# A change to a kernel

A Trainium2 kernel in Tile. Each change is traced through the code before it is run; then its result is given, and at the end why.

## The inputs

From the reference program:

~~~python
D_MODEL = 2048
BATCH = 1
SEQ = 256
DEPTH = 1
N_META = 16
HEAD_DIM = 64
RWKV_HEADS = 16
RWKV_WIDTH = RWKV_HEADS * HEAD_DIM
FOX_HEADS = 16
FOX_WIDTH = FOX_HEADS * HEAD_DIM
DECAY_LORA = 96
AAA_LORA = 96
GATE_LORA = 256
D_FF = -(-8 * D_MODEL // (3 * 256)) * 256
Q_BLOCK = 128
RMS_EPS = 1e-6
GN_EPS = 64e-5
ATTN_SCALE = HEAD_DIM ** -0.5
RWKV_SPLITS = (RWKV_WIDTH, 2 * RWKV_WIDTH, 3 * RWKV_WIDTH,
               3 * RWKV_WIDTH + DECAY_LORA, 3 * RWKV_WIDTH + DECAY_LORA + AAA_LORA)
RWKV_COLS = 3 * RWKV_WIDTH + DECAY_LORA + AAA_LORA + GATE_LORA
FOX_SPLITS = (FOX_WIDTH, 2 * FOX_WIDTH, 3 * FOX_WIDTH)
FOX_COLS = 3 * FOX_WIDTH + FOX_HEADS
N_IN = RWKV_COLS + FOX_COLS + 2 * D_MODEL
F32 = jnp.float32
HYENA_WIDTH = 1024
CONV_WIDTH = 3
FILTER_EMB_DIM = 33
FILTER_HIDDEN = 64
DECAY_TARGET = 1e-2
FAST_DECAY_PCT = 0.3
SLOW_DECAY_PCT = 1.5
DECAY_SHIFT = 0.05
N_HEADS = 8
QK_NOPE_DIM = 128
QK_ROPE_DIM = 64
V_HEAD_DIM = 128
Q_LORA_RANK = 512
def setup_inputs(seed=0):
    out = dict(first_inputs(seed))
    for name, value in second_inputs(seed + 1).items():
        if name != "x":
            out[name + "_2"] = value
    return out
def setup_inputs(seed=0):
    import zlib
    import numpy as np
    out = dict(_drawn_inputs(seed))
    spreads = {}
    factors = {'rwkv_w2': 4.346,
     'rwkv_a0': 2.86,
     'rwkv_k_k': 20.358,
     'rwkv_gn_b': 6.341,
     'fox_q_norm_g': 5.404,
     'fox_k_norm_g': 3.992,
     'hyena_conv_b_2': 3.141,
     'filt_b1_2': 3.743,
     'filt_b2_2': 3.249,
     'ffn_conv_b_2': 5.384,
     'rwkv_gn_w': 2.736,
     'q_norm_gain_2': 2.67}
    for name, (base, spread) in spreads.items():
        noise = np.random.default_rng([zlib.crc32(name.encode()), seed]).standard_normal(out[name].shape)
        drawn = base * np.exp(spread * noise) if base else spread * noise
        out[name] = __import__('jax').numpy.asarray(drawn.astype(out[name].dtype))
    for name, factor in factors.items():
        out[name] = (out[name] * factor).astype(out[name].dtype)
    return out
~~~

## The kernel

This version passes the check below. Parts that the changes do not touch are left out, as marked.

~~~python
import math
from contextlib import ExitStack
import numpy as np
import concourse.bacc as bacc
import concourse.bass as bass
import concourse.tile as tile
from concourse import mybir
from concourse.bass_utils import run_bass_kernel_spmd
F32 = mybir.dt.float32
F32R = mybir.dt.float32r
AF = mybir.ActivationFunctionType
ALU = mybir.AluOpType
AX = mybir.AxisListType
PSUM = bass.MemoryType.PSUM
P = 128
D = 2048
KT = D // P
S = 256
NM = 16
T = S + NM
PAD = 48
L = PAD + T
NC5 = L // 64
HID = 5632
HT = HID // P
C0 = math.exp(-0.5)
BIG = 1e30
PIECE = 8
ROOM = PIECE * (P + 16)
def col_layout():
    names = [
        ("n1", 16), ("n2", 16), ("pre", 16), ("post", 16), ("ffn", 16), ("postf", 16),
        ("mu_k", 8), ("mu_v", 8), ("mu_r", 8), ("mu_wf", 1), ("mu_ad", 1), ("mu_gd", 2),
        ("w0", 8), ("a0", 8), ("k_k", 8), ("k_a", 8), ("r_k", 8), ("gn_w", 8), ("gn_b", 8),
        ("qg", 1), ("kg", 1), ("fb", 1),
        ("cw", 72), ("cb", 24), ("hb", 8), ("qng", 4), ("kvg", 2), ("hog", 8), ("aog", 8),
        ("fcw", 132), ("fcb", 44), ("f_b1", 1), ("f_f1", 1), ("f_b2", 1), ("f_f2", 1),
    ]
    at, pos = {}, 0
    for n, w in names:
        at[n] = (pos, w)
# ... lines 42 to 48 stand in the diff
    for j in range(9):
        if j < 8:
            out += [("k", j), ("v", j), ("r", j)]
        if j:
            out += [("fk", j - 1), ("fq", j - 1), ("fv", j - 1)]
        for _ in range(GATES_PER_PAIR[j]):
            out.append(("g", g))
# ... lines 56 to 58 left out
    at, pos = {}, 0
    for n, w in names:
        at[n] = (pos, w)
        pos += w
    return at, pos
CON, NCON = layout([("ident", 128), ("ones", 128), ("bo", 128), ("i64", 64), ("z30", 30), ("eps", 2)])
CRW, NCRW = layout([("gmask", 128), ("lev", 5 * 64), ("scan", L)])
CFX, NCFX = layout([("caus", 2 * T)])
CML, NCML = layout([("perm", 128), ("cos", S), ("sin", S)])
CHY, NCHY = layout([("dft", 2 * 512), ("idft", 4 * S)])
CFI, NCFI = layout([("zpos", S), ("win", 2 * 1024)])
def shape_constants():
# ... lines 71 to 80 left out
    con = pack(CON, NCON, ident=np.eye(P), ones=np.ones((P, P)),
               bo=half[:, None] == half[None, :], i64=np.concatenate([np.eye(64)] * 2), z30=z30,
# ... lines 83 to 88 left out
    sc = np.ones((P, L))
    sc[:, ::64] = 0.0
    crw = pack(CRW, NCRW, gmask=np.concatenate([g, g]), lev=np.concatenate([lv, lv]), scan=sc)
    ca = [np.where(np.arange(T)[None, :] > p[:, None] + NM + P * b, BIG, 0.0) for b in range(2)]
# ... lines 93 to 121 left out
    return {"con": con, "crw": crw, "cfx": cfx, "cml": cml, "chy": chy, "cfi": cfi}
class Builder:
# ... lines 124 to 129 left out
    def pool(self, ctx, name, bufs=1, space=None, side=None, reuse="tile"):
        kw = {"reuse_waits": reuse}
        if space is not None:
            kw["space"] = space
        if side is not None:
            kw["side"] = side
        return ctx.enter_context(self.tc.tile_pool(name=name, bufs=bufs, **kw))
    def tl(self, pool, shape, tag, dt=F32, bufs=None):
        self.n += 1
        kw = {} if bufs is None else {"bufs": bufs}
        return pool.tile(list(shape), dt, tag=tag, name=f"{tag}_{self.n}", **kw)
    def ps(self, tag, shape=(P, 512)):
        self.n += 1
        return self.psum[tag].tile([P, 512], F32, tag=tag, name=f"ps{tag}_{self.n}")
    def col(self, n, i=0):
        s, w = COLS[n]
        assert i < w
        return self.cols[:, s + i : s + i + 1]
    def con(self, n, rows=P):
        s, w = CON[n]
        return self.cons[:rows, s : s + w]
# ... lines 151 to 153 left out
    def split(self, src, hi, lo):
        self.nc.scalar.copy(hi, src)
        self.nc.vector.tensor_tensor(out=lo, in0=src, in1=hi.bitcast(F32), op=ALU.subtract)
    def weights(self, src, kt, pools=None, size=PIECE, tag="w", off=0, pitch=P):
# ... lines 158 to 160 left out
        if pools:
            wh, wl = (self.tl(p, [P, size, P], tag + q, F32R) for p, q in ((phi, "h"), (plo, "l")))
        else:
            wh, wl = (self.tl(p, [P, ROOM], tag + q, F32R) for p, q in ((phi, "h"), (plo, "l")))
            at = 0 if pitch > P else off
            wh, wl = (x[:, at : at + size * pitch].rearrange("p (k c) -> p k c", k=size) for x in (wh, wl))
            wh, wl = (x[:, :, off - at : off - at + P] for x in (wh, wl))
        with self.tc.high_priority(offset=2000):
            self.lastw = nc.sync.dma_start(out=w[:, :kt], in_=src)
            self.split(w[:, :kt], wh[:, :kt], wl[:, :kt])
        return wh, wl
    def mm3(self, out, wh, wl, xh, xl, start, stop):
# ... lines 173 to 179 stand in the diff
            o = off(i) if callable(off) else off
            wh, wl = self.weights(w[i], PIECE, off=(o + 16) % 64 if i in away else o, pitch=pitch)
            for k in range(PIECE):
                yield wh[:, k], wl[:, k]
# ... lines 184 to 190 stand in the diff
            for ps, tok in zip(out, toks):
                wh, wl = next(st)
                self.mm3(ps, wh, wl, xh[:, k, tok], xl[:, k, tok], k == 0, k == kt - 1)
    def bank(self):
        self.nbank += 1
        return self.ps(self.banks[self.nbank % len(self.banks)])[:, :S]
    def gained(self, src, gain, hi, lo):
        self.last = self.nc.scalar.activation(out=hi, in_=src, func=AF.Copy, scale=gain)
        self.nc.vector.scalar_tensor_tensor(out=lo, in0=src, scalar=gain, in1=hi.bitcast(F32), op0=ALU.mult, op1=ALU.subtract)
    def sumsq(self, acc, src, first):
        nc = self.nc
        if first:
            nc.scalar.activation(out=acc, in_=src, func=AF.Square)
            return
        if id(acc) in self.pending:
            nc.gpsimd.tensor_tensor(out=acc, in0=acc, in1=self.pending[id(acc)], op=ALU.add)
        sq = self.tl(self.small, [P, S], "ssq", bufs=2)
        nc.scalar.activation(out=sq, in_=src, func=AF.Square)
        self.pending[id(acc)] = sq
    def total(self, acc, n=S):
        ps = self.ps("c")[:, :n]
        last = self.pending.pop(id(acc), None)
        self.nc.tensor.matmul(ps, lhsT=self.con("ones"), rhs=acc, start=True, stop=last is None)
        if last is not None:
            self.nc.tensor.matmul(ps, lhsT=self.con("ones"), rhs=last, start=False, stop=True)
        return ps
    def squares(self, out, src):
        nc = self.nc
        def add(a, b, n):
            nc.vector.tensor_tensor(out=out[:, a : a + n], in0=out[:, a : a + n], in1=out[:, b : b + n], op=ALU.add)
        for k in range(0, KT, 4):
            nc.scalar.activation(out=out[:, k : k + 4], in_=src[:, k : k + 4], func=AF.Square)
            if k:
# ... lines 224 to 236 stand in the diff
    def rstd(self, out, ss, n, scale, eps, floor=None, pool=None, warm=None):
        nc = self.nc
        v = self.tl(pool or self.small, [P, L if pool is None else n], "rs_v")[:, :n]
        r = self.tl(pool or self.small, [P, L if pool is None else n], "rs_r")[:, :n]
        q = self.tl(pool or self.small, [P, L if pool is None else n], "rs_q")[:, :n]
        if floor is None:
            at = (1e-6, 64e-5).index(eps)
            nc.scalar.activation(out=r, in_=ss, func=AF.Abs_reciprocal_sqrt, scale=scale, bias=self.con("eps")[:, at : at + 1])
            nc.vector.tensor_scalar(out=v, in0=ss, scalar1=scale, scalar2=eps, op0=ALU.mult, op1=ALU.add)
# ... lines 246 to 249 left out
        for x in (r, r, r, q, q, q) if warm is not None else ():
            nc.tensor.matmul(warm, lhsT=self.con("ones"), rhs=x, start=True, stop=True)
        nc.vector.scalar_tensor_tensor(out=q, in0=q, scalar=-0.5, in1=v, op0=ALU.mult, op1=ALU.mult)
        nc.vector.scalar_tensor_tensor(out=out, in0=q, scalar=1.5, in1=r, op0=ALU.add, op1=ALU.mult)
    def run(self):
        nc, tc, a, ctx = self.nc, self.tc, self.a, self.ctx
        g = self.g = self.pool(ctx, "g")
        self.small = self.pool(ctx, "small", 1)
        self.cols = self.tl(g, [P, NCOLS], "cols")
        self.cons = self.tl(g, [P, NCON], "con")
        nc.scalar.dma_start(out=self.cols[:, :KT], in_=a["cols"][:, :KT])
# ... lines 261 to 266 stand in the diff
        real = slice(NM, T)
        al = slice(0, S)
        spill = nc.dram_tensor("spill_h", (P, KT, S), F32, kind="Internal").ap()
        spill2 = nc.dram_tensor("spill_h2", (P, KT, S), F32, kind="Internal").ap()
        with ExitStack() as right:
            with ExitStack() as pa:
# ... lines 273 to 286 left out
            with ExitStack() as pb:
                xp = self.pool(pb, "x2")
                xh = self.tl(xp, [P, KT, S], "x2h", F32R)
                xl = self.tl(xp, [P, KT, S], "x2l", F32R)
                st = self.stream("w_o", 32, (15, 19, 23))
                for i in range(KT):
                    ps = self.bank()
                    self.dense(ps, st, KT, mh, ml, al)
                    self.residual(i, ps, "n2", xh, xl)
                    next(filters, None)
# ... lines 297 to 304 left out
                self.phase_glu(xh, xl, hh, hl)
            with ExitStack() as pc:
                xp = self.pool(pc, "x3")
                xh = self.tl(xp, [P, KT, S], "x3h", F32R)
                xl = self.tl(xp, [P, KT, S], "x3l", F32R)
                st = self.stream("w_down", 32, (1, 3, 7))
                for i in range(KT):
                    ps = self.bank()
                    self.dense(ps, st, HT, hh, hl, al)
                    self.residual(i, ps, "pre", xh, xl)
# ... lines 315 to 324 left out
                self.phase_mix(xh, xl, ys, rs)
            with ExitStack() as pe:
                xp = self.pool(pe, "x4")
                xh = self.tl(xp, [P, KT, S], "x4h", F32R)
                xl = self.tl(xp, [P, KT, S], "x4l", F32R)
# ... lines 330 to 333 left out
                bring, mix = self.phase_out(pf, ys, rs, xh, xl)
# ... lines 335 to 339 left out
                self.phase_conv_glu(xh, xl, hh, hl, bring, mix, spill2, pf)
# ... lines 341 to 344 left out
    def residual(self, i, ps, gain, xh, xl):
        h = self.h[:, i]
        self.nc.vector.tensor_tensor(out=h, in0=ps, in1=h, op=ALU.add)
        self.sumsq(self.acc, h, i == 0)
        self.gained(h, self.col(gain, i), xh[:, i], xl[:, i])
    def fox_setup(self, pr):
        nc, a = self.nc, self.a
        w = self.pfx = self.pool(pr, "pf")
        self.pfx2 = self.pool(pr, "pf2", 2)
        cfx = self.tl(w, [P, NCFX], "cfx")
        with self.tc.issue_after(self.last.ins):
            nc.scalar.dma_start(out=cfx, in_=a["cfx"])
        self.caus = cfx.rearrange("p (b t) -> p b t", b=2)
        self.qgs = self.tl(w, [P, 1], "qgs")
        nc.vector.tensor_scalar(out=self.qgs, in0=self.col("qg"), scalar1=-0.125, scalar2=None, op0=ALU.mult)
    def forget_gates(self):
        nc, w = self.nc, self.pfx
        e, one = (self.tl(w, [P, T], n)[:32] for n in ("fk", "fq"))
        x = self.logf
        nc.vector.memset(one, 1.0)
        nc.vector.tensor_scalar(out=x, in0=x, scalar1=self.col("fb")[:32], scalar2=None, op0=ALU.add)
        nc.scalar.activation(out=e, in_=x, func=AF.Abs)
        nc.scalar.activation(out=e, in_=e, func=AF.Exp, scale=-1.0)
        nc.scalar.activation(out=e, in_=e, func=AF.Ln, bias=self.con("ones")[:32, :1])
        nc.vector.scalar_tensor_tensor(out=x, in0=x, scalar=0.0, in1=e, op0=ALU.min, op1=ALU.subtract)
        nc.vector.tensor_tensor_scan(out=e, data0=one, data1=x, initial=0.0, op0=ALU.mult, op1=ALU.add)
        self.cum = self.tl(w, [P, T], "fcum", F32R)
        self.oh = self.tl(w, [P, 16], "foh", F32R)
        for i in (0, 64):
            nc.scalar.copy(self.cum[i : i + 32], e)
            nc.vector.tensor_tensor(out=self.cum[i + 32 : i + 64], in0=e, in1=self.cum[:32].bitcast(F32), op=ALU.subtract)
            for k in (i, i + 32):
# ... lines 377 to 388 stand in the diff
        nc.tensor.transpose(ps[:, 1], v[:, 128:256], ident)
        nc.tensor.transpose(ps[:16, 2], v[:, 256:272], ident)
# ... lines 391 to 400 stand in the diff
                nc.tensor.matmul(ps, lhsT=sel, rhs=self.cum[hs], start=True, stop=False)
                nc.tensor.matmul(ps[:, :n], lhsT=qn[hs, 128 * b : 128 * b + 128], rhs=kn[hs, :n], start=False, stop=True)
                sc = self.tl(w2, [P, T], "fsc")[:, :n]
                mx = self.tl(w2, [P, 1], "fmx")
# ... lines 405 to 410 stand in the diff
                    nc.tensor.transpose(ps[:16, 2], sc[:, 128:144], ident)
                    nc.scalar.copy(pt[:, 0], ps[:, 0])
                else:
                    nc.tensor.transpose(ps[:, 1], sc[:, 128:256], ident)
# ... lines 415 to 440 stand in the diff
        nc.scalar.activation(out=sc, in_=sc, func=AF.Exp, scale=sign, bias=mx, accum_out=sm)
        nc.vector.reciprocal(out=sm, in_=sm)
        nc.vector.tensor_scalar(out=sc, in0=sc, scalar1=sm, scalar2=None, op0=ALU.mult)
    def phase_merge(self, pa, mh, ml, filters):
        nc, a = self.nc, self.a
        al = slice(0, S)
        w = self.pool(pa, "pmgy")
        w2 = self.pool(pa, "pmg", 2)
        ys = []
        for n, sp in (("ya", self.sp_ya), ("yb", self.sp_yb)):
            yh, yl = (self.tl(w, [P, 8, S], n + q, F32R) for q in "hl")
            ys.append((sp, yh, yl))
# ... lines 453 to 458 left out
        st = self.stream("w_ab", 48, (1, 3))
        self.banks = "dac"
        for i in range(KT):
            if i >= 8:
                k = 2 * (i - 8)
                with self.tc.issue_after(self.last.ins):
                    nc.scalar.dma_start(out=self.h[:, k : k + 2], in_=a["xT"][:, k : k + 2, NM:T])
            g = self.tl(w2, [P, 2, S], "gates")
            nc.scalar.dma_start(out=g, in_=self.sp_g[2 * i : 2 * i + 2].rearrange("j p s -> p j s"))
            for q in range(2):
                ps = self.bank()
                self.dense(ps, st, 8, *ys[q][1:], al)
                nc.vector.scalar_tensor_tensor(out=g[:, q], in0=g[:, q], scalar=1.0, in1=ps, op0=ALU.add, op1=ALU.mult)
            m = self.tl(w2, [P, S], "merged")
            nc.vector.tensor_tensor(out=m, in0=g[:, 0], in1=g[:, 1], op=ALU.add)
            self.gained(m, 0.5, mh[:, i], ml[:, i])
            if i == 2:
                with self.tc.issue_after(self.last.ins):
                    next(filters)
            elif i > 2:
                next(filters, None)
    def phase_glu(self, xh, xl, hh, hl):
        nc, a = self.nc, self.a
        al = slice(0, S)
        R = self.R[:, :S]
        with ExitStack() as c:
            w2 = self.pool(c, "pglu", 2)
            st = self.stream("w_gu", 48, (2, 6))
            for i in range(HT):
                ps = self.bank()
                self.dense(ps, st, KT, xh, xl, al)
# ... lines 490 to 492 left out
                ps = self.bank()
                self.dense(ps, st, KT, xh, xl, al)
# ... lines 495 to 498 left out
    def conv3(self, ps, taps, bias, R, w2, tag):
# ... lines 500 to 505 left out
        nc.vector.tensor_scalar(out=c, in0=p[:, 1 : S + 1], scalar1=taps[1], scalar2=bias, op0=ALU.mult, op1=ALU.add)
        nc.vector.scalar_tensor_tensor(out=c, in0=p[:, 0:S], scalar=taps[0], in1=c, op0=ALU.mult, op1=ALU.add)
        nc.vector.scalar_tensor_tensor(out=c, in0=p[:, 2 : S + 2], scalar=taps[2], in1=c, op0=ALU.mult, op1=ALU.add)
        return c
    def phase_mix(self, xh, xl, ys, rs):
# ... lines 511 to 513 left out
        with ExitStack() as c:
# ... lines 515 to 557 left out
            qn, kn, qr = (self.tl(w, [P, n, S], t) for n, t in ((8, "mqn"), (8, "mkn"), (4, "mqr")))
            vt = self.tl(w, [P, 2, 1024], "mvt")
# ... lines 560 to 573 left out
            for q in range(2):
                wh, wl = self.weights(a["w_v2"][q], PIECE)
                wh, wl = (x.rearrange("p (k x) c -> p k (x c)", k=2) for x in (wh, wl))
# ... lines 577 to 587 left out
            for h in range(8):
                hs = slice(64 * (h % 2), 64 * (h % 2) + 64)
# ... lines 590 to 596 left out
                sc = self.tl(w2, [P, 2, S], "msc")
# ... lines 598 to 604 left out
                        nc.tensor.transpose(pT[:, s_, b], sc[:, b, 128 * s_ : 128 * s_ + 128], self.con("ident"))
                pt = self.tl(w, [P, NCML], "cml")[:, : 4 * P].rearrange("p (s b x) -> p s b x", s=2, b=2)
# ... lines 607 to 618 left out
        for hi, lo, at in jobs:
# ... lines 620 to 626 left out
        w2 = self.pool(c, "pfl2", 2, side="right")
# ... lines 628 to 652 left out
        ps = self.ps("b")[:64, :S]
        nc.tensor.matmul(ps, lhsT=fw[:33, 0:64], rhs=cfi[:33, 0:S], start=True, stop=True)
        h1 = sine(ps, self.col("f_b1"), self.col("f_f1"), "s1")
        ps = self.ps("b")[:64, :S]
        nc.tensor.matmul(ps, lhsT=fw[:, 64:128], rhs=h1, start=True, stop=True)
# ... lines 658 to 698 left out
    def hyena(self, w, w2, inproj, ys, acc):
# ... lines 700 to 703 left out
        st = {}
# ... lines 705 to 708 left out
        def step(j):
# ... lines 710 to 719 left out
                nc.tensor.transpose(ps[:, b], u[:, 128 * b : 128 * b + 128], self.con("ident"))
# ... lines 721 to 728 left out
            for f in range(2):
# ... lines 730 to 737 left out
                t1, t2 = (self.tl(w2, [P, S], n) for n in ("hp1", "hp2"))
# ... lines 739 to 742 left out
                t1, t2 = (self.tl(w2, [P, S], n) for n in ("hp1", "hp2"))
# ... lines 744 to 759 left out
    def phase_out(self, pf, ys, rs, xh, xl):
# ... lines 761 to 763 left out
        st = self.stream("w_out2", 32, (2, 6, 13, 17))
# ... lines 765 to 786 left out
    def phase_conv_glu(self, xh, xl, hh, hl, bring, mix, spill, pf):
# ... lines 788 to 790 left out
        with ExitStack() as c:
            st = self.stream("w_up2", 48, (16, 20))
# ... lines 793 to 818 left out
    def phase_last(self, pg, hh, hl, spill):
# ... lines 820 to 824 left out
        gain = self.tl(w, [P, D], "gain")
# ... lines 826 to 833 left out
                nc.tensor.transpose(ps[:, P * i : P * i + P], h[:, 4 * c + i, P * b : P * b + P], self.con("ident"))
            nc.scalar.copy(hT[:, b, 512 * c : 512 * c + 512], ps)
        for g in range(4):
            gs = slice(512 * g, 512 * g + 512)
            ps = [self.ps("a"), self.ps("d")]
            for i in range(HT // 2):
                wh, wl = (x.rearrange("p (k x) c -> p k (x c)", k=2) for x in self.weights(a["w_down2"][22 * g + i], PIECE, off=48))
# ... lines 841 to 857 left out
        for g in range(4):
            for b in range(2):
                gs = slice(512 * g, 512 * g + 512)
# ... lines 861 to 863 left out
    def phase_x(self, pa):
# ... lines 865 to 867 left out
        self.xh = self.tl(px, [P, KT, T], "xh", F32R)
        self.xl = self.tl(px, [P, KT, T], "xl", F32R)
        with ExitStack() as ph:
# ... lines 871 to 888 left out
            for _ in at:
                next(self.order)
            with self.tc.issue_after(self.last.ins):
                nc.scalar.dma_start(out=self.cons, in_=a["con"])
# ... lines 893 to 895 left out
            nc.tensor.matmul(ss[:, :T], lhsT=self.con("ones"), rhs=xt[:, 0], start=True, stop=True)
            self.rstd(self.R, ss[:, :T], T, 1.0 / D, 1e-6)
    def proj(self, kind, j, t0):
        assert next(self.order) == (kind, j)
        ps = self.ps("d")[:, : T - t0]
        self.dense(ps, self.win, KT, self.xh, self.xl, slice(t0, T))
        return ps
    def lerp(self, ps, mu, t0, t1, out):
        nc = self.nc
        p = self.tl(self.prw2, [P, T + 2], "p")
        d = self.tl(self.prw, [P, T], "lerp_d")
        if t0 == 0:
            nc.gpsimd.memset(p[:, 0:1], 0.0)
        nc.vector.tensor_tensor(out=p[:, 1 + t0 : 1 + T], in0=ps, in1=self.R[:, t0:T], op=ALU.mult)
        n = T - t1
        nc.vector.tensor_tensor(out=d[:, :n], in0=p[:, t1:T], in1=p[:, t1 + 1 : T + 1], op=ALU.subtract)
        nc.vector.scalar_tensor_tensor(out=out, in0=d[:, :n], scalar=mu, in1=p[:, t1 + 1 : T + 1],
                                       op0=ALU.mult, op1=ALU.add)
    def phase_heads(self):
# ... lines 915 to 918 left out
        with ExitStack() as pr:
# ... lines 920 to 923 left out
            self.psm = self.pool(pr, "psm", 1)
            crw = self.tl(w, [P, NCRW], "crw")
            with self.tc.issue_after(self.last.ins):
# ... lines 927 to 932 left out
            self.per = []
            for i in range(2):
                d = {n: self.tl(w, [P, m], f"{n}{i}") for n, m in (("kz", L), ("zv", 64 + L), ("zr", L))}
                nc.gpsimd.memset(d["zv"][:, : 64 + PAD], 0.0)
                nc.gpsimd.memset(d["zr"][:, :64], 0.0)
                nc.gpsimd.memset(d["kz"][:, :PAD], 0.0)
                self.per.append(d)
            self.sg, self.av = (self.tl(w, [P, L], n) for n in ("sg", "av"))
            for x in (self.sg, self.av):
                nc.gpsimd.memset(x[:, :PAD], 0.0)
# ... lines 943 to 945 left out
            z = self.tl(w, [P, L], "sq")[:, :T]
            self.lerp(first[0], self.col("mu_wf"), 0, 0, z)
            nc.vector.tensor_copy(self.logf, z[:32])
            th = self.tl(w, [P, L], "t1")[:, :T]
            nc.scalar.activation(out=th, in_=z, func=AF.Tanh)
            self.split(th, self.twh, self.twl)
            z = self.tl(w, [P, L], "sq")[:, :T]
            self.lerp(first[1], self.col("mu_ad"), 0, 0, z)
            self.split(z, self.adh, self.adl)
            self.bo, self.bm = (self.tl(wx, [P, P], n, F32R) for n in ("bo", "bm"))
# ... lines 956 to 972 stand in the diff
            z = self.tl(w, [P, L], "sq")[:, :T]
            self.lerp(self.first[2 + i], self.col("mu_gd", i), 14, 16, z[:, :S])
            th = self.tl(w, [P, L], "t1")[:, :T]
            nc.scalar.activation(out=th[:, :S], in_=z[:, :S], func=AF.Tanh, scale=0.5)
            nc.vector.tensor_scalar(out=th[:, :S], in0=th[:, :S], scalar1=0.5, scalar2=0.5, op0=ALU.mult, op1=ALU.add)
            self.split(th[:, :S], self.gdh[:, i], self.gdl[:, i])
    def gate(self):
        nc, i = self.nc, self.ngate
        self.ngate += 1
        ps = self.proj("g", i, NM)
        t = self.acc
# ... lines 984 to 999 stand in the diff
            self.mm3(ps, lh[:, i], ll[:, i], xh, xl, True, True)
            nc.scalar.activation(out=out[:, PAD:], in_=ps, func=AF.Tanh, scale=0.5, bias=self.half[:, 8 * i + j : 8 * i + j + 1])
            nc.vector.tensor_scalar(out=out[:, PAD:], in0=out[:, PAD:], scalar1=0.5, scalar2=0.5, op0=ALU.mult, op1=ALU.add)
        cc = self.tl(w, [P, 2, L], "cc")
        nc.vector.tensor_tensor_scan(out=cc[:, 0], data0=self.crw("scan"), data1=sg, initial=0.0, op0=ALU.mult, op1=ALU.add)
        nc.vector.tensor_tensor(out=cc[:, 1], in0=cc[:, 0], in1=sg, op=ALU.subtract)
        ee = self.tl(w, [P, 2, L], "ee")
        ep = self.tl(w, [P, L], "ep")
        nc.scalar.activation(out=ee, in_=cc, func=AF.Exp, scale=-C0)
# ... lines 1009 to 1019 stand in the diff
        t1 = self.tl(w, [P, L], "t1")
        kf = self.tl(w, [P, L], "kf")
        nc.vector.tensor_tensor(out=t1, in0=kk, in1=av, op=ALU.mult)
        nc.vector.tensor_tensor(out=bk[:, :, 0], in0=c64(t1), in1=c64(ep), op=ALU.mult)
        nc.vector.tensor_scalar(out=t1, in0=av, scalar1=1.0, scalar2=self.col("k_a", j), op0=ALU.subtract, op1=ALU.mult)
        nc.vector.scalar_tensor_tensor(out=kf, in0=t1, scalar=1.0, in1=z, op0=ALU.add, op1=ALU.mult)
        nc.vector.tensor_tensor(out=bk[:, :, 1], in0=c64(kf), in1=c64(ep), op=ALU.mult)
# ... lines 1027 to 1053 stand in the diff
        nc.gpsimd.tensor_copy(ed, ee[:, 0].rearrange("p (c t) -> p c t", t=64)[:, :, 63])
# ... lines 1055 to 1070 stand in the diff
            nc.gpsimd.tensor_tensor(out=m[:, c0:], in0=lt[:, c0:], in1=lev[:, i].unsqueeze(1).broadcast_to([P, NC5 - c0, 64]), op=ALU.mult)
            return m
        eye = self.con("i64").unsqueeze(1)
        hss = (slice(0, 64), slice(64, 128))
        xt = self.tl(w2, [P, NC5, 64], "xt")
        nc.vector.tensor_tensor(out=xt, in0=level(0), in1=eye.broadcast_to([P, NC5, 64]), op=ALU.add)
        pv = lambda: self.ps("a")[:, : NC5 * 64].rearrange("p (c t) -> p c t", c=NC5)
        flat = lambda x: x.rearrange("p c t -> p (c t)")
        xn = self.tl(w, [P, NC5, 64], "xn")
        nc.vector.transpose(flat(xn), flat(xt))
        xf = self.tl(w2, [P, NC5, 64], "xtf")
        for lv in range(1, 5):
# ... lines 1083 to 1094 stand in the diff
                    nc.tensor.matmul(ps[hs, c], lhsT=pp[hs, c], rhs=xt[hs, c], start=True, stop=True)
            xn = self.tl(w, [P, NC5, 64], "xn")
            nc.vector.transpose(flat(xn)[:, 64 * c0 :], flat(ps)[:, 64 * c0 :])
            if lv < 4:
                xt = self.tl(w2, [P, NC5, 64], "xt")
                nc.scalar.copy(xt[:, c0:], ps[:, c0:])
            else:
# ... lines 1102 to 1107 stand in the diff
            for h in (0, 64):
                nc.tensor.matmul(ps[h + 32 : h + 64, c], lhsT=lt[h : h + 32, c + 1, 32:64], rhs=xn[h : h + 32, c + 1, 0:32],
# ... lines 1110 to 1115 stand in the diff
                nc.tensor.matmul(ps[h : h + 32, c], lhsT=y5[h + 32 : h + 64, c], rhs=xf[h + 32 : h + 64, c + 1, 32:64],
                                 start=True, stop=True, tile_position=(h + 32, h))
# ... lines 1118 to 1138 stand in the diff
                    nc.tensor.matmul(ps[hs, :64], lhsT=bt[:, c, hs], rhs=uv[:, c, hs], start=True, stop=True)
                sn = self.tl(w2, [P, 64], "st")
                if c == 0:
# ... lines 1142 to 1168 stand in the diff
        nc.vector.tensor_tensor(out=yc, in0=yc, in1=ps, op=ALU.mult)
        nc.scalar.dma_start(out=self.sp_ya[j], in_=yc)
def tiles_of(w):
    k, m = w.shape
    return np.ascontiguousarray(w.reshape(k // P, P, m // P, P).transpose(2, 1, 0, 3))
def stream_of(blocks):
# ... lines 1175 to 1180 left out
def host(i):
# ... lines 1182 to 1189 left out
    fq, fk, fv, fl = w[:, 3520:4544], w[:, 4544:5568], w[:, 5568:6592], w[:, 6592:6608]
    ga, gb = w[:, 6608:8656], w[:, 8656:]
    blk = lambda m, j: m[:, P * j : P * j + P]
    parts = {"wf": np.concatenate([padcols(fl, 0, 16), wd], 1), "ad": padcols(ad, 0, 32), "gd": gd, "k": k, "v": v,
             "r": r, "fk": fk, "fq": fq, "fv": fv}
# ... lines 1195 to 1199 left out
    w2 = np.pad(f("rwkv_w2")[0], ((32, 0), (0, 0)))
# ... lines 1201 to 1203 left out
    pairs = lambda m: blocks_of(m).reshape(2, HT, KT, P, P).swapaxes(0, 1).reshape(-1, KT, P, P)
    out["w_ab"] = plain(np.concatenate([f("w_branch_a")[0], f("w_branch_b")[0]], 0))
    out["w_o"] = plain(f("w_o")[0])
    out["w_gu"] = stream_of(pairs(f("w_gate_up")[0]))
    out["w_down"] = plain(f("w_down")[0])
    w = f("w_in_2")[0]
    x0, x1, vv = w[:, :1024], w[:, 1024:2048], w[:, 2048:3072]
    kpe = w[:, 3840:]
    order = [w[:, 3072:3840], kpe, kpe]
    for j in range(8):
        order += [blk(x1, j), blk(vv, j), blk(x0, j)]
# ... lines 1215 to 1224 left out
    out["w_up2"] = side(pairs(f("w_up_2")[0]), 6)
# ... lines 1226 to 1231 left out
    def put(n, v, at=0):
# ... lines 1233 to 1274 left out
~~~

## The check

Each version is built for the chip and then run in the instruction-level simulator with its race detector on. The run must end, and the outputs must be finite and agree with the reference within bounds. A version can fail by a data race, a semaphore race, a deadlock, NaN or inf, wrong values, a read of memory that it has not written, or a refusal by the build. The simulator fills memory that was never written with NaN and refuses most reads of bytes that still belong to an earlier tile. Tile gives a tile its slot at its first write; tiles of one tag take their slots in the order in which the code first writes them, while other ready work may be reordered; a deadlock over slots is found when the kernel is built.

## Change 1, to the kernel above

~~~diff
--- before.py
+++ after.py
@@ -42,7 +42,7 @@
         pos += w
     return at, pos
 COLS, NCOLS = col_layout()
-GATES_PER_PAIR = (2, 0, 2, 3, 3, 2, 2, 2, 0)
+GATES_PER_PAIR = (5, 2, 3, 2, 3, 2, 3, 5, 0)
 def in_order():
     out = [("wf", 0), ("ad", 0), ("gd", 0), ("gd", 1)]
     g = 0
@@ -173,7 +173,7 @@
         nc = self.nc
         nc.tensor.matmul(out, lhsT=wh, rhs=xh, start=start, stop=False)
         nc.tensor.matmul(out, lhsT=wl, rhs=xh, start=False, stop=False)
-        nc.tensor.matmul(out, lhsT=wh, rhs=xl, start=False, stop=stop)
+        return nc.tensor.matmul(out, lhsT=wh, rhs=xl, start=False, stop=stop)
     def stream(self, name, off=0, away=(), pitch=P):
         w = self.a[name]
         for i in range(w.shape[0]):
@@ -184,7 +184,24 @@
     def dense(self, out, st, kt, xh, xl, tok):
         for k in range(kt):
             wh, wl = next(st)
-            self.mm3(out, wh, wl, xh[:, k, tok], xl[:, k, tok], k == 0, k == kt - 1)
+            m = self.mm3(out, wh, wl, xh[:, k, tok], xl[:, k, tok], k == 0, k == kt - 1)
+            if self.chains and k % 8 == 7:
+                self.tick(m.ins)
+    def tick(self, ins):
+        for c in list(self.chains):
+            with self.tc.issue_after(ins):
+                if next(c, self) is self:
+                    self.chains.remove(c)
+    def chain(self, c):
+        next(c)
+        self.chains.append(c)
+        return c
+    def drain(self, chains):
+        for c in chains:
+            for _ in c:
+                pass
+            if c in self.chains:
+                self.chains.remove(c)
     def group(self, out, st, kt, xh, xl, toks, bring):
         for k in range(kt):
             bring(k)
@@ -224,13 +241,16 @@
                 add(0, k, 4)
         add(0, 2, 2)
         add(0, 1, 1)
-    def headsum(self, ps, w, src, n, pool=None):
+    def headsum(self, bank, w, src, n, pool=None):
         hi, lo = (self.tl(pool or self.small, [P, L if pool is None else n], t)[:, :n] for t in ("rs_r", "rs_q"))
         hi = hi.bitcast(F32R)
         lo = lo.bitcast(F32R)
         self.split(src, hi, lo)
+        yield
+        ps = self.ps(bank)[:, :n]
         self.nc.tensor.matmul(ps, lhsT=w, rhs=hi, start=True, stop=False)
         self.nc.tensor.matmul(ps, lhsT=w, rhs=lo, start=False, stop=True)
+        return ps
     def warm_rsqrt(self, src):
         t = self.tl(self.small, [P, 1], "warm")
         self.nc.scalar.activation(out=t, in_=src, func=AF.Abs_reciprocal_sqrt)
@@ -261,6 +281,7 @@
         self.wraw = self.pool(ctx, "wraw", 3)
         self.whi = self.pool(ctx, "whi", 3)
         self.wlo = self.pool(ctx, "wlo", 3)
+        self.chains = []
         self.psum = {t: self.pool(ctx, "ps" + t, 2, PSUM) for t in "dabc"}
         self.R = self.tl(g, [P, T], "R")
         self.acc = self.tl(g, [P, S], "acc")
@@ -377,12 +398,17 @@
                 nc.scalar.copy(self.oh[k : k + 32], self.con("ident")[:32, :16])
     def fox_pair(self, j):
         nc, w, w2 = self.nc, self.pfx, self.pfx2
-        ident = self.con("ident")
-        kn = self.headnorm(self.proj("fk", j, 0), 0, w, w2, "fk", self.col("kg"))
-        qn = self.headnorm(self.proj("fq", j, NM), NM, w, w2, "fq", self.qgs)
+        n = []
+        self.chain(self.headnorm(n, self.proj("fk", j, 0), 0, w, w2, "fk", self.col("kg")))
+        self.chain(self.headnorm(n, self.proj("fq", j, NM), NM, w, w2, "fq", self.qgs))
         ps = self.proj("fv", j, 0)
         v = self.tl(w, [P, T], "fv")
         nc.vector.tensor_tensor(out=v, in0=ps, in1=self.R, op=ALU.mult)
+        return self.chain(self.fox_heads(j, *n, v))
+    def fox_heads(self, j, kn, qn, v):
+        nc, w, w2 = self.nc, self.pfx, self.pfx2
+        ident = self.con("ident")
+        yield
         vt = self.tl(w2, [P, 3, P], "fvt")
         ps = self.ps("b").rearrange("p (c x) -> p c x", c=4)
         nc.tensor.transpose(ps[:, 0], v[:, 0:128], ident)
@@ -391,10 +417,22 @@
         nc.scalar.copy(vt[:, 0:2], ps[:, 0:2])
         nc.scalar.copy(vt[:16, 2], ps[:16, 2])
         y = self.tl(w2, [P, S], "fy")
+        pt = None
+        def values(h, pt):
+            hs = slice(64 * h, 64 * h + 64)
+            out = self.ps("a")[:, :S]
+            nc.tensor.matmul(out[hs], lhsT=vt[:, 0, hs], rhs=pt[:, 0:2], start=True, stop=False)
+            nc.tensor.matmul(out[hs, 0:128], lhsT=vt[:16, 1, hs], rhs=pt[:16, 3], start=False, stop=False)
+            nc.tensor.matmul(out[hs, 128:256], lhsT=vt[:, 1, hs], rhs=pt[:, 2], start=False, stop=False)
+            nc.tensor.matmul(out[hs, 128:256], lhsT=vt[:16, 2, hs], rhs=pt[:16, 4], start=False, stop=True)
+            nc.scalar.copy(y[hs], out[hs])
         for h in range(2):
             hs = slice(64 * h, 64 * h + 64)
             sel = self.oh[hs, 2 * j + h : 2 * j + h + 1].broadcast_to([64, P])
-            pt = self.tl(w, [P, 5, P], "fpt")
+            scs = []
+            yield
+            if h:
+                values(0, pt)
             for b in range(2):
                 n = NM + 128 * (b + 1)
                 ps = self.ps("b")[:, :T]
@@ -405,6 +443,11 @@
                 nc.vector.tensor_tensor_reduce(out=sc, in0=ps[:, :n], in1=self.caus[:, b, :n], scale=1.0, scalar=3e38,
                                                op0=ALU.add, op1=ALU.min, accum_out=mx)
                 self.softmax(sc, mx, -1.0, w2)
+                scs.append(sc)
+            yield
+            yield
+            pt = self.tl(w, [P, 5, P], "fpt")
+            for b, sc in enumerate(scs):
                 ps = self.ps("b").rearrange("p (c x) -> p c x", c=4)
                 nc.tensor.transpose(ps[:, 0], sc[:, 0:128], ident)
                 if b == 0:
@@ -415,26 +458,21 @@
                     nc.tensor.transpose(ps[:16, 2], sc[:, 256:272], ident)
                     nc.scalar.copy(pt[:, 1:3], ps[:, 0:2])
                 nc.vector.tensor_copy(pt[:16, 3 + b], ps[:16, 2])
-            out = self.ps("b")[:, :S]
-            nc.tensor.matmul(out[hs], lhsT=vt[:, 0, hs], rhs=pt[:, 0:2], start=True, stop=False)
-            nc.tensor.matmul(out[hs, 0:128], lhsT=vt[:16, 1, hs], rhs=pt[:16, 3], start=False, stop=False)
-            nc.tensor.matmul(out[hs, 128:256], lhsT=vt[:, 1, hs], rhs=pt[:, 2], start=False, stop=False)
-            nc.tensor.matmul(out[hs, 128:256], lhsT=vt[:16, 2, hs], rhs=pt[:16, 4], start=False, stop=True)
-            nc.scalar.copy(y[hs], out[hs])
+        yield
+        values(1, pt)
         nc.scalar.dma_start(out=self.sp_yb[j], in_=y)
-    def headnorm(self, ps, t0, w, w2, tag, gain):
+    def headnorm(self, res, ps, t0, w, w2, tag, gain):
         nc = self.nc
         n = T - t0
         z = self.tl(w, [P, T], tag)[:, :n]
         nc.vector.tensor_tensor(out=z, in0=ps, in1=self.R[:, t0:], op=ALU.mult)
         sq = self.tl(w, [P, T], "fsq")[:, :n]
         nc.scalar.activation(out=sq, in_=z, func=AF.Square)
-        ps = self.ps("b")[:, :n]
-        self.headsum(ps, self.bo, sq, n, w)
+        ps = yield from self.headsum("b", self.bo, sq, n, w)
         zn = self.tl(w2, [P, T], tag + "n")[:, :n]
         self.rstd(zn, ps, n, 1.0 / 64, 1e-6, pool=w)
         nc.vector.scalar_tensor_tensor(out=zn, in0=z, scalar=gain, in1=zn, op0=ALU.mult, op1=ALU.mult)
-        return zn
+        res.append(zn)
     def softmax(self, sc, mx, sign, w2):
         nc = self.nc
         sm = self.tl(w2, [P, 1], "smx_s")
@@ -956,17 +994,24 @@
             nc.vector.tensor_copy(self.bo, self.con("bo"))
             nc.vector.tensor_scalar(out=self.bm, in0=self.con("bo"), scalar1=1.0 / 64, scalar2=None, op0=ALU.mult)
             self.fox_setup(pr)
+            pairs, fox = [], None
             for j in range(9):
                 if j < 8:
-                    self.rwkv_pair(j, w)
-                if j == 0:
-                    self.forget_gates()
+                    self.rwkv_inputs(j)
+                    self.drain(pairs[-2:-1])
+                    pairs.append(self.chain(self.rwkv_pair(j, w)))
                 if j:
-                    self.fox_pair(j - 1)
-                for _ in range(GATES_PER_PAIR[j]):
+                    self.drain(fox)
+                    fox = [self.fox_pair(j - 1)]
+                else:
+                    fox = []
+                for i in range(GATES_PER_PAIR[j]):
                     self.gate()
+                    if i == 1 and j == 0:
+                        self.forget_gates()
             while self.ngate < 32:
                 self.gate()
+            self.drain(list(self.chains))
     def gate_inputs(self):
         nc, w = self.nc, self.prw
         for i in range(2):
@@ -984,16 +1029,18 @@
         nc.vector.tensor_tensor(out=t, in0=ps, in1=self.R[:, NM:], op=ALU.mult)
         nc.scalar.activation(out=t, in_=t, func=AF.Tanh, scale=0.5)
         nc.scalar.dma_start(out=self.sp_g[i], in_=t)
+    def rwkv_inputs(self, j):
+        z, zv, zr = (self.per[j % 2][n] for n in ("kz", "zv", "zr"))
+        self.lerp(self.proj("k", j, 0), self.col("mu_k", j), 0, 0, z[:, PAD:])
+        self.lerp(self.proj("v", j, 0), self.col("mu_v", j), 0, 0, zv[:, 64 + PAD :])
+        if j == 0:
+            self.gate_inputs()
+        self.lerp(self.proj("r", j, 14), self.col("mu_r", j), 14, 16, zr[:, 64:])
     def rwkv_pair(self, j, w):
         nc, a, per = self.nc, self.a, self.per[j % 2]
         w2 = self.prw2
         z, zv, zr = (per[n] for n in ("kz", "zv", "zr"))
         sg, av = self.sg, self.av
-        self.lerp(self.proj("k", j, 0), self.col("mu_k", j), 0, 0, z[:, PAD:])
-        self.lerp(self.proj("v", j, 0), self.col("mu_v", j), 0, 0, zv[:, 64 + PAD :])
-        if j == 0:
-            self.gate_inputs()
-        self.lerp(self.proj("r", j, 14), self.col("mu_r", j), 14, 16, zr[:, 64:])
         lh, ll = self.weights(a["lora"][j][:, 0:2], 2, (self.psm,) * 3, 2)
         for i, (xh, xl, out) in enumerate(((self.twh, self.twl, sg), (self.adh, self.adl, av))):
             ps = self.ps("b")[:, :T]
@@ -1009,11 +1056,18 @@
         nc.scalar.activation(out=ep, in_=cc[:, 0], func=AF.Exp, scale=C0)
         sq = self.tl(w, [P, L], "sq")
         nc.scalar.activation(out=sq, in_=z, func=AF.Square, scale=self.col("k_k", j))
-        ps = self.ps("b")[:, :L]
-        self.headsum(ps, self.bo, sq, L)
+        ps = yield from self.headsum("b", self.bo, sq, L)
         kk = self.tl(w, [P, L], "kk")
         self.rstd(kk, ps, L, 1.0, 0.0, floor=1e-24)
         nc.vector.scalar_tensor_tensor(out=kk, in0=z, scalar=self.col("k_k", j), in1=kk, op0=ALU.mult, op1=ALU.mult)
+        uv = self.tl(w2, [P, NC5, P], "uv")
+        v0 = self.tl(w2, [P, NC5, 64], "v0")
+        for c0, n in ((0, 3), (3, 2)):
+            ps = self.ps("a").rearrange("p (c x) -> p c x", c=4)
+            for c in range(n):
+                nc.tensor.transpose(ps[:, c], zv[:, 64 * (c0 + c) : 64 * (c0 + c) + 128], self.con("ident"))
+            nc.scalar.copy(uv[64:128, c0 : c0 + n], ps[64:128, :n])
+            nc.vector.tensor_copy(v0[:64, c0 : c0 + n], ps[64:128, :n, 0:64])
         bk = self.tl(w, [P, NC5, 2, 64], "bk")
         ar = self.tl(w2, [P, NC5, 2, 64], "ar")
         c64 = lambda x: x.rearrange("p (c t) -> p c t", t=64)
@@ -1027,27 +1081,14 @@
         nc.vector.scalar_tensor_tensor(out=ar[:, :, 0], in0=c64(kk), scalar=-1.0, in1=c64(ee[:, 1]), op0=ALU.mult, op1=ALU.mult)
         nc.vector.tensor_tensor(out=ar[:, :, 1], in0=c64(zr), in1=c64(ee[:, 0]), op=ALU.mult)
         nc.vector.scalar_tensor_tensor(out=t1[:, 64:], in0=zr[:, 64:], scalar=self.col("r_k", j), in1=kf[:, 64:], op0=ALU.mult, op1=ALU.mult)
-        ps = self.ps("b")[:, :S]
-        self.headsum(ps, self.bo, t1[:, 64:], S)
+        yield
+        ps = yield from self.headsum("b", self.bo, t1[:, 64:], S)
         bv = self.tl(w2, [P, S], "bv")
         nc.vector.tensor_tensor(out=bv, in0=ps, in1=zv[:, 128:], op=ALU.mult)
         gs = [self.tl(w2, [P, NC5, 2, 64], f"gs{h}") for h in range(2)]
         lt = self.tl(w, [P, NC5, 64], "lt")
         ka = self.tl(w2, [64, NC5, 64], "ka")
         gm = self.crw("gmask").rearrange("p (x t) -> p x t", x=2)
-        for h in range(2):
-            hs = slice(64 * h, 64 * h + 64)
-            for c0, n in ((0, 1), (1, 4)):
-                ps = self.ps("a").rearrange("p (c x t) -> p c x t", c=4, x=2)
-                for c in range(n):
-                    nc.tensor.matmul(ps[:, c], lhsT=bk[hs, c0 + c], rhs=ar[hs, c0 + c], start=True, stop=True)
-                nc.vector.tensor_tensor(out=gs[h][:, c0 : c0 + n], in0=ps[:, :n], in1=gm.unsqueeze(1).broadcast_to([P, n, 2, 64]), op=ALU.mult)
-                nc.scalar.copy(lt[hs, c0 : c0 + n], ps[0:64, :n, 0])
-                if h == 0:
-                    nc.vector.tensor_tensor(out=ka[:, c0 : c0 + n], in0=ps[64:128, :n, 0],
-                                            in1=gm[64:128, 0].unsqueeze(1).broadcast_to([64, n, 64]), op=ALU.mult)
-        uv = self.tl(w2, [P, NC5, P], "uv")
-        v0 = self.tl(w2, [64, NC5, 64], "v0")
         bt = self.tl(w2, [P, NC5, P], "bt")
         bs = self.tl(w, [P, NC5, P], "bs")
         ed = self.tl(w2, [P, NC5], "ed")
@@ -1055,16 +1096,27 @@
         for c in range(NC5 - 1):
             nc.vector.tensor_scalar(out=bs[:, c], in0=bk[:, c].rearrange("p x t -> p (x t)"),
                                     scalar1=ed[:, c : c + 1], scalar2=None, op0=ALU.mult)
+        yield
+        p0 = self.ps("b").rearrange("p (h x t) -> p h x t", h=4, x=2)
+        p4 = [self.ps("a").rearrange("p (c x t) -> p c x t", c=4, x=2) for h in range(2)]
+        for h in range(2):
+            hs = slice(64 * h, 64 * h + 64)
+            for c0, n, ps in ((0, 1, p0[:, h : h + 1]), (1, 4, p4[h])):
+                for c in range(n):
+                    nc.tensor.matmul(ps[:, c], lhsT=bk[hs, c0 + c], rhs=ar[hs, c0 + c], start=True, stop=True)
+        for h in range(2):
+            hs = slice(64 * h, 64 * h + 64)
+            for c0, n, ps in ((0, 1, p0[:, h : h + 1]), (1, 4, p4[h])):
+                nc.vector.tensor_tensor(out=gs[h][:, c0 : c0 + n], in0=ps[:, :n], in1=gm.unsqueeze(1).broadcast_to([P, n, 2, 64]), op=ALU.mult)
+                nc.scalar.copy(lt[hs, c0 : c0 + n], ps[0:64, :n, 0])
+                if h == 0:
+                    nc.vector.tensor_tensor(out=ka[:, c0 : c0 + n], in0=ps[64:128, :n, 0],
+                                            in1=gm[64:128, 0].unsqueeze(1).broadcast_to([64, n, 64]), op=ALU.mult)
+        yield
         ps = self.ps("a").rearrange("p (c x) -> p c x", c=4)
         for c in range(4):
             nc.tensor.transpose(ps[:, c], bs[:, c], self.con("ident"))
         nc.scalar.copy(bt[:, 0:4], ps)
-        for c0, n in ((0, 3), (3, 2)):
-            ps = self.ps("a").rearrange("p (c x) -> p c x", c=4)
-            for c in range(n):
-                nc.tensor.transpose(ps[:, c], zv[:, 64 * (c0 + c) : 64 * (c0 + c) + 128], self.con("ident"))
-            nc.scalar.copy(uv[64:128, c0 : c0 + n], ps[64:128, :n])
-            nc.vector.tensor_copy(v0[:, c0 : c0 + n], ps[64:128, :n, 0:64])
         lev = self.crw("lev").rearrange("p (l t) -> p l t", l=5)
         def level(i, c0=0):
             m = self.tl(w, [P, NC5, 64], "lm")
@@ -1083,12 +1135,14 @@
             c0 = 0 if lv <= 3 else 1
             n = NC5 - c0
             lm = level(lv, c0)
+            yield
             ps = pv()
             for c in range(c0, NC5):
                 for hs in hss:
                     nc.tensor.matmul(ps[hs, c], lhsT=lm[hs, c], rhs=xn[hs, c], start=True, stop=True)
             pp = self.tl(w, [P, NC5, 64], "pp")
             nc.vector.tensor_tensor(out=pp[:, c0:], in0=ps[:, c0:], in1=eye.broadcast_to([P, n, 64]), op=ALU.add)
+            yield
             ps = pv()
             for c in range(c0, NC5):
                 for hs in hss:
@@ -1102,6 +1156,14 @@
                 nc.scalar.copy(xf[:, c0:], ps[:, c0:])
             if lv == 3:
                 nc.gpsimd.tensor_copy(xf[:, 0], xt[:, 0])
+        yield
+        ps = self.ps("c")[:, : NC5 * 64].rearrange("p (c t) -> p c t", c=NC5)
+        for c in range(NC5):
+            for h, hs in enumerate(hss):
+                kat, vv = (ka[:, c], v0[:64, c]) if h == 0 else (gs[1][64:128, c, 0], uv[64:128, c, 64:128])
+                nc.tensor.matmul(ps[hs, c], lhsT=kat, rhs=vv, start=True, stop=True)
+        kv = v0
+        nc.scalar.copy(kv, ps)
         ps = self.ps("a")[:, :P].rearrange("p (c t) -> p c t", c=4)
         y5 = self.tl(w, [P, 4, 32], "y5")
         for c in range(4):
@@ -1110,6 +1172,7 @@
                                  start=True, stop=True, tile_position=(h, h + 32))
         nc.vector.tensor_copy(y5[32:64], ps[32:64])
         nc.scalar.copy(y5[96:128], ps[96:128])
+        yield
         ps = self.ps("a")[:, :P].rearrange("p (c t) -> p c t", c=4)
         for c in range(4):
             for h in (0, 64):
@@ -1118,21 +1181,34 @@
         nc.vector.tensor_copy(xf[0:32, 1:, 32:64], ps[0:32])
         nc.scalar.copy(xf[64:96, 1:, 32:64], ps[64:96])
         yc = self.tl(w2, [P, S], "yc")
-        st = None
-        for c in range(NC5):
-            ps = self.ps("c")
-            for h, hs in enumerate(hss):
-                kat, vv = (ka[:, c], v0[:, c]) if h == 0 else (gs[1][64:128, c, 0], uv[64:128, c, 64:128])
-                nc.tensor.matmul(ps[hs, :64], lhsT=kat, rhs=vv, start=True, stop=c == 0)
-                if c:
-                    nc.tensor.matmul(ps[hs, :64], lhsT=ar[hs, c, 0], rhs=st[hs], start=False, stop=True)
-            rhs = self.tl(w2, [P, 64], "rhs")
-            nc.vector.tensor_copy(rhs, ps[:, :64])
+        def inner(c, rhs):
             ps = self.ps("c")
             for hs in hss:
                 nc.tensor.matmul(ps[hs, :64], lhsT=xf[hs, c], rhs=rhs[hs], start=True, stop=True)
             nc.scalar.copy(uv[0:64, c, 0:64], ps[0:64, :64])
             nc.vector.tensor_copy(uv[0:64, c, 64:128], ps[64:128, :64])
+        def outer(c, st):
+            ps = self.ps("c")
+            for h, hs in enumerate(hss):
+                nc.tensor.matmul(ps[hs, :64], lhsT=uv[:, c, hs], rhs=gs[h][:, c, 1], start=True, stop=False)
+                nc.tensor.matmul(ps[hs, :64], lhsT=st[hs], rhs=ar[hs, c, 1], start=False, stop=True)
+            nc.scalar.copy(yc[:, 64 * (c - 1) : 64 * c], ps[:, :64])
+        inner(0, kv[:, 0])
+        st = None
+        for c in range(NC5):
+            if c:
+                yield
+                rhs = self.tl(w2, [P, 64], "rhs")
+                ps = self.ps("c")
+                for hs in hss:
+                    nc.tensor.matmul(ps[hs, :64], lhsT=ar[hs, c, 0], rhs=st[hs], start=True, stop=True)
+                nc.vector.tensor_tensor(out=rhs, in0=ps[:, :64], in1=kv[:, c], op=ALU.add)
+                if c > 1:
+                    outer(c - 1, old)
+                yield
+                inner(c, rhs)
+            old = st
+            yield
             if c < NC5 - 1:
                 ps = self.ps("c")
                 for h, hs in enumerate(hss):
@@ -1142,27 +1218,21 @@
                     nc.vector.tensor_copy(sn, ps[:, :64])
                 else:
                     nc.vector.scalar_tensor_tensor(out=sn, in0=st, scalar=ed[:, c : c + 1], in1=ps[:, :64], op0=ALU.mult, op1=ALU.add)
-            if c:
-                ps = self.ps("c")
-                for h, hs in enumerate(hss):
-                    nc.tensor.matmul(ps[hs, :64], lhsT=uv[:, c, hs], rhs=gs[h][:, c, 1], start=True, stop=False)
-                    nc.tensor.matmul(ps[hs, :64], lhsT=st[hs], rhs=ar[hs, c, 1], start=False, stop=True)
-                nc.scalar.copy(yc[:, 64 * (c - 1) : 64 * c], ps[:, :64])
-            if c < NC5 - 1:
                 st = sn
-        ps = self.ps("c")[:, :S]
-        self.headsum(ps, self.bm, yc, S, self.psm)
+            else:
+                outer(c, st)
+        ps = yield from self.headsum("c", self.bm, yc, S, self.psm)
         nc.vector.tensor_tensor(out=yc, in0=yc, in1=ps, op=ALU.subtract)
         sq = self.tl(self.prx, [P, S], "gsq")
         nc.scalar.activation(out=sq, in_=yc, func=AF.Square)
-        ps = self.ps("c")[:, :S]
-        self.headsum(ps, self.bm, sq, S, self.psm)
+        ps = yield from self.headsum("c", self.bm, sq, S, self.psm)
         rs = self.tl(self.prx, [P, S], "gsq")
         self.rstd(rs, ps, S, 1.0, 64e-5, pool=self.psm)
         nc.vector.tensor_tensor(out=yc, in0=yc, in1=rs, op=ALU.mult)
         nc.vector.tensor_scalar(out=yc, in0=yc, scalar1=self.col("gn_w", j), scalar2=self.col("gn_b", j), op0=ALU.mult, op1=ALU.add)
         nc.vector.tensor_tensor(out=yc, in0=yc, in1=bv, op=ALU.add)
         lh, ll = self.weights(a["lora"][j][:, 2:4], 2, (self.psm,) * 3, 2, "g")
+        yield
         ps = self.ps("c")[:, :S]
         for i in range(2):
             self.mm3(ps, lh[:, i], ll[:, i], self.gdh[:, i], self.gdl[:, i], i == 0, i == 1)
~~~

### Trace

1. Hunks in order.
- `GATES_PER_PAIR`: new counts, sum 25; shifts `in_order` and the ticks.
- `mm3` returns its last matmul; `dense` calls `tick` at `k % 8 == 7`; `chain`, `drain`, `self.chains` added.
- `headsum` becomes a generator: `split` into tags `rs_r`/`rs_q`, a yield, then PSUM tile and matmuls.
- `fox_pair` splits into chained `headnorm` and `fox_heads`; `values` moves to PSUM tag "a"; `fsc` tiles and `fpt` live across yields.
- Pair loop: `rwkv_inputs`, drains, `forget_gates` moved after gate 1 of j=0.
- `rwkv_pair`: `v0` grows to 128 partitions; `p0` (tag "b") and `p4` (tag "a") hold the G matmuls; `kv` aliases `v0`; `inner`/`outer`; yields.

2. Tick count. KT=16, so each `proj` ticks twice (k=7, 15). `chain` runs the first segment at once. Yields in `rwkv_pair`: headsum 1, plain 2, headsum 3, plain 4, 5, levels 6–13, 14, 15, c=0 16, c=1..4 17–28, headsums 29, 30, last 31. Call segment s the code after yield s; it runs at tick s.
Ticks between chaining pair j and chaining pair j+1: fox 6 (j>0), gates 2G, inputs 6. j=0: 16. j=1: 6+4+6=16. j=2: 18. j=3: 16. j=7: then j=8 has fox only. Whether `gate_inputs` ticks is not an issue: it reads `self.first`. Pair 0 needs 31 ticks and gets 32 before its drain, so it ends by itself.

3. Does `n` hold `kn, qn` at `*n`? The fk chain finishes its second segment at the first tick of `proj("fq")`, the fq chain at the first tick of `proj("fv")`. Both are appended, in order, before `self.fox_heads(j, *n, v)`. The `rs_r`/`rs_q` tiles of pool `w`: fk's hi/lo are read by its matmuls before `rstd` reallocates, and fq's split follows. Consistent.

4. `forget_gates` writes `self.cum`, `self.oh` during j=0; `fox_heads` first reads them at j=1. Its tiles use tags "fk", "fq", finished before fox 0. The projection order in the loop is k, v, r, fk, fq, fv, gates, matching `in_order`; the remaining 7 gates come from the `while` loop, and their place in `in_order` is in lines left out.

5. Single-slot tags in `w` across pairs. Pair j+1 starts when pair j has run at least segment 16. `lt`, `xn`, `y5` are last read in segments 14–15; `bk`, `bs`, `ee` earlier. `w2` tags (`ar`, `gs`, `uv`, `v0`, `yc`) are shared by at most two live pairs, given `self.drain(pairs[-2:-1])`; the bufs of `prw2` are in lines left out. `per[j % 2]` is rewritten by `rwkv_inputs(j+2)`, long after `bv` in segment 3. `self.small` `rs_*`: hi/lo of pair j+1 are consumed one tick later, and pair j's tail uses `psm`. Inside `psm`, pair j's tail at segments 28–31 ends by tick 31, before pair j+1 reaches 28.

6. PSUM slots. Tags have 2 banks. No PSUM tile of "a", "b", "c" is held across a yield: `headsum` allocates after its yield, and each level reads `ps` before the next yield. `p0` plus two `p4` fit 1 of "b" and 2 of "a". The "d" tile open in `dense` is untouched by chains. `fsc`: two tiles in `pfx2` (2 bufs), read by transposes two ticks later, before h=1 allocates. `values(0, pt)` precedes the next `fpt`. The `st` tag: at c=2 `outer(1, old)` reads sn0 while sn1 is live; sn2 is allocated two segments later, after that read. Two slots suffice.

7. Algebra. `kv[hs, c]` holds the old first matmul, added after `ar·st`: same sum. `outer(c-1, old)` uses the state before step c-1, as the original did: at c=2, `old` was set in c=1 to sn0. At c=4 `outer(4, st)` uses sn3. `uv[0:64, c]` is written by `inner(c)` before `bt` and `outer` read it. `nc.scalar.copy(kv, ps)` overwrites `v0` after the matmuls reading `v0[:64, c]`, a WAR that Tile tracks; it writes all 128 partitions, 320 columns, all written by matmuls. `tensor_tensor(out=rhs, in0=ps, in1=kv[:, c])` has one PSUM input, legal.

8. Row tiles writing one bank: `p0`.
`p0 = self.ps("b").rearrange("p (h x t) -> p h x t", h=4, x=2)` is one tile, one 2 KiB bank. For h=0: `matmul(p0[:, 0], lhsT=bk[0:64, 0], rhs=ar[0:64, 0])`, output partitions 0–127 (lhsT free size 2×64), columns 0–127, row tile starting at 0. For h=1: `lhsT=bk[64:128, 0]`, row tile starting at 64, output partitions 0–127, columns 128–255 of the same bank.
Both write all four quadrants of one bank from different row tiles. The Trainium skill, "PSUM — Partial Sum Buffer", states that different row tiles cannot access one bank at once, that software must synchronise them, and that such writes of one tiling mode into one bank × quadrant raise the collision, disjoint columns notwithstanding for other pairings too.
What orders them? Between the two stand four h=0 matmuls into `p4[0]`, a different bank. The Trainium skill, "TensorE: Matmul & The Clock Gate", says matmuls start and end in program order, while different row tiles overlap; that is queue order, with no wait on the first write's completion. All readers of `p0` are now in the second `for h` loop, after both writes, so no cross-engine wait falls between them. Tile gives these two TensorE writes into one tile only queue order, insufficient across row tiles of one tiling mode that write one bank × quadrant. In the removed block each (h, c0) took its own `self.ps("a")` tile: h=0 and h=1 met in one bank only through slot reuse, which waited on the VectorE and ScalarE readers. That wait is gone. On the chip the four intervening matmuls may separate the writes in time, but no semaphore does.

9. Other row-tile sharing. The kv matmuls use row 0 into `ps[0:64, c]` and row 64 into `ps[64:128, c]`: different quadrants of one bank. The bank rule in step 8 is per bank × quadrant, so these are disjoint. `outer` mixes a full-row matmul and a 64-row one into the same output as an accumulation pair, unchanged lines. `values` keeps its `lhsT` and `rhs` operands at partition 0. `start=True` on the second `p0` matmul clears only bits, and nothing accumulates there afterwards.

10. `issue_after` edges point from chain instructions to an earlier dense matmul on TensorE; chain work never feeds that matmul's group through a later-traced slot, given steps 5 and 6. The `lora` weights use `psm` tags, apart from the stream. Space growth is nil, since a 64-partition tile already reserved all partitions.

11. Weighing. Ticks, slots and algebra close. The open fault is step 8: two row tiles write one PSUM bank and the same quadrants with no synchronisation, on every schedule, first in pair 0 segment 4. The uncertainty is whether the detector credits the intervening matmuls as ordering. A slot deadlock from unseen pool sizes ranks second. The forecast is a PSUM bank conflict.

Verdict before the run: it fails with a data race (chance of passing: 25 in 100).

### Result

The version failed with a data race.

~~~text
PsumBankConflict: PSUM bank conflict (core 0): PE WRITE(psb_155_923) and the earlier PE WRITE(psb_155_923) both use PSUM bank 4, partitions 0-31, and nothing orders them: the earlier instruction is PE instruction #518 and engine PE is only synchronized with PE instructions through #497. PSUM collision: two Tensor Engine matmuls from different row tiles (stationary operands at SBUF partitions 0 and 64, tiling mode 64x128) write the same PSUM bank quadrant (partitions 0-127 and 0-127) without ordering. The PE array runs different row tiles of one tiling mode concurrently; on trn2 this is NRT error 1004 (PSUM_COLLISION) at 4 or more fp32 columns per matmul and silently wrong sums at 1-2 columns.
Prior Instruction I-926 :  PE Matmult out=[dt.float32@psb_155_923_set:[[512, 128], [1, 128]]] in=[dt.float32@ar_131_797_set:[[640, 64], [1, 128]], dt.float32@bk_130_796_set:[[640, 64], [1, 128]]] start_tensor_calc=True stop_tensor_calc=True tile_size=(64, 128) tile_position=(0, 0) 
Current Instruction I-931 :  PE Matmult out=[dt.float32@psb_155_923_set+128:[[512, 128], [1, 128]]] in=[dt.float32@ar_131_797_set+40960:[[640, 64], [1, 128]], dt.float32@bk_130_796_set+40960:[[640, 64], [1, 128]]] start_tensor_calc=True stop_tensor_calc=True tile_size=(64, 128) tile_position=(64, 0)  update:S[PE_49]+=9
~~~

## Why change 1 failed

Another version passed the same check. Against the failing version:

~~~diff
--- before.py
+++ after.py
@@ -1097,16 +1097,15 @@
             nc.vector.tensor_scalar(out=bs[:, c], in0=bk[:, c].rearrange("p x t -> p (x t)"),
                                     scalar1=ed[:, c : c + 1], scalar2=None, op0=ALU.mult)
         yield
-        p0 = self.ps("b").rearrange("p (h x t) -> p h x t", h=4, x=2)
-        p4 = [self.ps("a").rearrange("p (c x t) -> p c x t", c=4, x=2) for h in range(2)]
+        p0, p4 = ([self.ps(t).rearrange("p (c x t) -> p c x t", c=4, x=2) for h in range(2)] for t in "ba")
         for h in range(2):
             hs = slice(64 * h, 64 * h + 64)
-            for c0, n, ps in ((0, 1, p0[:, h : h + 1]), (1, 4, p4[h])):
+            for c0, n, ps in ((0, 1, p0[h]), (1, 4, p4[h])):
                 for c in range(n):
                     nc.tensor.matmul(ps[:, c], lhsT=bk[hs, c0 + c], rhs=ar[hs, c0 + c], start=True, stop=True)
         for h in range(2):
             hs = slice(64 * h, 64 * h + 64)
-            for c0, n, ps in ((0, 1, p0[:, h : h + 1]), (1, 4, p4[h])):
+            for c0, n, ps in ((0, 1, p0[h]), (1, 4, p4[h])):
                 nc.vector.tensor_tensor(out=gs[h][:, c0 : c0 + n], in0=ps[:, :n], in1=gm.unsqueeze(1).broadcast_to([P, n, 2, 64]), op=ALU.mult)
                 nc.scalar.copy(lt[hs, c0 : c0 + n], ps[0:64, :n, 0])
                 if h == 0:
~~~

`p0 = self.ps("b").rearrange("p (h x t) -> p h x t", h=4, x=2)` is one tile, hence one bank. `matmul(ps[:, c], lhsT=bk[hs, c0 + c], rhs=ar[hs, c0 + c])` writes it twice: I-926 (h=0, row tile (0, 0), columns 0–127) and I-931 (h=1, row tile (64, 0), offset +128, columns 128–255), both on partitions 0–127. The four matmuls into `p4[0]` lie between them, and the readers of `p0` follow both writes, so only queue order relates them; TensorE was synchronized through #497, the first write is #518.

The rule comes from the Trainium skill, "PSUM — Partial Sum Buffer", and the message repeats it: different row tiles of one tiling mode must not write one bank × quadrant without software synchronisation. In the passing kernel the same matmul line took a fresh `self.ps("a")` tile per (h, c0); h=1 reused h=0's bank only after the VectorE and ScalarE readers released it.

The repair builds `p0` as two "b" tiles, `p0[h]`, both live at once, so each row tile has its own bank: a cure.

Overlapping writes of 128 columns raise error 1004 on trn2. The Trainium skill, "TensorE: Matmul & The Clock Gate", has matmuls start and end in program order but does not say whether four intervening matmuls rule out the overlap; on a chip this was not run.

The trace in hindsight. The forecast was right. Step 8 decided it: it named both writes into `p0`, their row tiles, columns and the lost wait on slot reuse. The message settles step 11's doubt: the detector does not credit the four `p4[0]` matmuls as ordering. The passing version differs only in `p0`, so the second-ranked slot deadlock does not occur in the build, and the ticks, slots and algebra of steps 2–7 hold in the simulator, as do step 9's writes to separate quadrants. Steps 4 and 5 rested on left-out lines: the place of the last 7 gates in `in_order` and the bufs of `prw2`.

To carry over. When a change packs outputs of matmuls of one tiling mode whose operands start at different SBUF partitions (0 and 64) into one PSUM tile, check whether they write the same quadrants of that bank; disjoint columns and matmuls in between do not synchronise them.
